# A change to a kernel

A Trainium2 kernel in Tile for eight cores. Each change is traced through the code before it is run; then its result is given, and at the end why.

## The inputs

From the reference program:

~~~python
D_MODEL = 1024
BATCH = 1
SEQ = 1024
DEPTH = 1
D_MIX = D_MODEL
D_A = D_MIX // 2
D_B = D_MIX - D_A
HEADS_A = 4
HEAD_DIM_A = D_A // HEADS_A
HEADS_B = 8
CHUNK = 128
CONV_B_WIDTH = 31
D_FF = 2816
CONV_F_WIDTH = 3
D_IN = 2 * D_A + 2 * D_B
LN_EPS = 1e-5
DEEPNORM_ALPHA = (2.0 * DEPTH) ** 0.25
DEEPNORM_BETA = (8.0 * DEPTH) ** -0.25
kernel_name = "hybrid_sgu_conformer_convffn_deepnorm"
_first_inputs = setup_float32
_narrow_inputs = setup_float32
~~~

The reference program's inputs, by name, type and shape, before any split over the cores:

~~~text
x: bfloat16 [1, 1024, 1024]
w_in: bfloat16 [1024, 2048]
b_in: bfloat16 [2048]
ln_a_g: bfloat16 [4, 128]
ln_a_b: bfloat16 [4, 128]
w_spatial: bfloat16 [4, 128, 128]
b_spatial: bfloat16 [4, 128]
conv_b_w: bfloat16 [31, 512]
conv_b_b: bfloat16 [512]
ln_b_g: bfloat16 [512]
ln_b_b: bfloat16 [512]
w_out: bfloat16 [1024, 1024]
b_out: bfloat16 [1024]
ln1_g: bfloat16 [1024]
ln1_b: bfloat16 [1024]
w_up: bfloat16 [1024, 5632]
conv_f_w: bfloat16 [3, 5632]
conv_f_b: bfloat16 [5632]
w_down: bfloat16 [2816, 1024]
ln2_g: bfloat16 [1024]
ln2_b: bfloat16 [1024]
~~~

## The kernel

This version passes the check below.

~~~python
import numpy as np
import ml_dtypes
import concourse.bass as bass
import concourse.tile as tile
from contextlib import ExitStack
from concourse import mybir
from concourse.libnrt import PhysicalAddress, logical_to_physical_core_id
from concourse.kernels.custom_comms.operand import get_peer_info
BF = mybir.dt.bfloat16
F32 = mybir.dt.float32
ALU = mybir.AluOpType
ACTF = mybir.ActivationFunctionType
ALPHA = 2.0 ** 0.25
EPS = 1e-5
G8 = [list(range(8))]
DFF = 2816
FF = 352
FFB = [(0, 128), (128, 128), (256, 96)]
RT2 = 0.7071067811865476
SHARD8 = ("core_a", "core_b", "hbm")
def input_shard_spec():
    return {"w_down": (SHARD8, None), "x": (None, SHARD8, None)}
def _consts():
    bf = ml_dtypes.bfloat16
    eye = np.eye(128, dtype=np.float32)
    hi = np.float32(np.float32(ALPHA).astype(bf))
    lo = np.float32(np.float32(ALPHA - float(hi)).astype(bf))
    tri = np.triu(np.ones((128, 128), np.float32))
    sel = np.zeros((128, 2, 32), np.float32)
    comb = np.zeros((128, 128), np.float32)
    for p in range(128):
        for s in range(2):
            sel[p, s, 16 * s + p % 16] = 1.0
        comb[p, p % 32::32] = 0.25
    dm = np.tile(np.eye(32, dtype=np.float32), (4, 1))
    pm = np.zeros((128, 4, 36), np.float32)
    for i in range(4):
        for s in range(31):
            pm[s, i, 30 - s + i] = 1.0
    early = np.concatenate([eye, dm, pm.reshape(128, 144)], axis=1)
    rest = np.concatenate([hi * eye, lo * eye, tri, comb, sel.reshape(128, 64)], axis=1)
    return early.astype(bf), rest.astype(bf)
class _InOrder:
    def __init__(self, tc, eng):
        self._tc, self._eng = tc, eng
    def __getattr__(self, name):
        fn = getattr(self._eng, name)
        def call(*a, **k):
            ins = fn(*a, **k)
            self._tc.keep_in_program_order(ins)
            return ins
        return call
def kernel(tc, ins, outs):
    nc = tc.nc
    full = lambda h: h[tuple(slice(None) for _ in h.shape)]
    ins = {k: full(v) for k, v in ins.items()}
    outf = full(outs[0]).flatten_outer_dims()
    x = ins["x"].flatten_outer_dims()
    eye_c, rest_c = _consts()
    eye_d = nc.inline_tensor(eye_c, name="eyed")
    rest_d = nc.inline_tensor(rest_c, name="restd")
    T, V, A, G, S = (_InOrder(tc, e) for e in (nc.tensor, nc.vector, nc.scalar, nc.gpsimd, nc.sync))
    with ExitStack() as st:
        P = st.enter_context(tc.tile_pool(name="p", bufs=1))
        W2 = st.enter_context(tc.tile_pool(name="w2", bufs=3))
        PS = st.enter_context(tc.tile_pool(name="ps", bufs=8, space=bass.MemoryType.PSUM))
        def bank(dt=F32):
            return PS.tile([128, 512 if dt == F32 else 1024], dt, tag="b", name="bank")
        def sb(shape, dt=BF, name=None, tag=None):
            return P.tile(shape, dt, name=name, tag=tag or name)
        xin = [sb([128, n], BF, f"xin{i}") for i, n in enumerate((2048, 2048, 2048, 2048))]
        x1all = [sb([128, 8, n], BF, f"x1all{i}") for i, n in enumerate((128, 128, 256, 256, 256))]
        parts = [sb([128, 1024], BF, f"part{i}") for i in range(8)]
        gall = sb([128, 8, 2, 256], BF, "gall")
        gath = [gall] + [t[:].rearrange("p (n f) -> p n f", n=8) for t in xin[:3]]
        rybt = sb([128, 8, 64], BF, "rybt")
        ryat = sb([128, 8, 64], BF, "ryat")
        xs = sb([128, 1024], BF, "xs")
        S.dma_start(out=xs[:], in_=x[:, :])
        early = sb([128, 304], BF, "early")
        ident, dmask, perm = early[:, 0:128], early[:, 128:160], early[:31, 160:304]
        A.dma_start(out=early[:], in_=eye_d[:, :])
        pid = nc.partition_id()
        hv = pid % 2
        head = pid // 2
        cc = st.enter_context(tc.collective(
            replica_groups=G8,
            shared_outs=[t[:] for t in xin + x1all + parts + [gall, rybt, ryat]],
            sems=26))
        sems = list(cc.sems)
        S_X, S_CB, S_YA, S_X1, S_PT, S_G = 0, 5, 7, 8, 13, 21
        def send(dst, src, sem, wait=None, **kw):
            inc = cc.remote_dma_broadcast_einops(dst, src, remote_sem=sems[sem], **kw)
            tc.keep_in_program_order(cc.last_trigger)
            cc.wait_inc(sems[sem], inc, acquire=[dst if wait is None else wait])
        w_in = ins["w_in"].rearrange("(k p) n -> p k n", p=128)
        wzb = sb([128, 8, 2, 64], BF, "wzb")
        for ag in (1, 0):
            S.dma_start(out=wzb[:, :, ag, :], in_=w_in[:, :, bass.ds(pid * 64 + 1024 + 512 * ag, 64)])
        wv = [sb([128, 4, 128], BF, f"wv{i}") for i in range(2)]
        load_wv = lambda i: S.dma_start(out=wv[i][:], in_=w_in[:, 4 * i:4 * i + 4, bass.ds(head * 128 + 512, 128)])
        load_wv(0)
        zz = sb([128, 512], BF, "zz")
        V.memset(zz[:], 0.0)
        ones = sb([1, 512], BF, "ones")
        V.memset(ones[:], 1.0)
        bi = ins["b_in"].rearrange("(q c) -> q c", c=512).rearrange("(o q) c -> o q c", o=1)
        bag = sb([1, 2, 64], BF, "bag")
        A.dma_start(out=bag[:], in_=bi[:, 2:4, bass.ds(pid * 64, 64)])
        tp = sb([31, 64], BF, "tp")
        G.dma_start(out=tp[:], in_=ins["conv_b_w"][:, bass.ds(pid * 64, 64)])
        buv = sb([1, 2, 128], BF, "buv")
        A.dma_start(out=buv[:], in_=bi[:, 0:2, bass.ds(head * 128, 128)])
        dsc = sb([1, 8], F32, "dsc")
        V.memset(dsc[:], 0.0)
        A.activation(dsc[:, 0:4], dsc[:, 4:8], ACTF.Sigmoid)
        mhalf = sb([128, 4], F32, "mhalf")
        V.memset(mhalf[:], -0.5)
        yb = sb([128, 2, 264], BF, "yb")
        V.memset(yb[:, :, 0:8], 0.0)
        def dummy(n):
            d = bank()
            for _ in range(n):
                T.matmul(d[:], zz[:, 0:128], zz[:], start=True, stop=True)
        PC = [(0, 2), (2, 2), (4, 2), (6, 2)]
        where = {k: (i, k - k0) for i, (k0, n) in enumerate(PC) for k in range(k0, k0 + n)}
        for i, (k0, n) in enumerate(PC):
            b = bank(BF)
            for q in range(n):
                T.transpose(b[:, q * 128:(q + 1) * 128], xs[:, (k0 + q) * 128:(k0 + q + 1) * 128], ident)
            xsT = sb([128, n * 128], BF, f"xsT{i}")
            V.tensor_copy(xsT[:], b[:, 0:n * 128])
            send(xin[i][:].rearrange("p (r f) -> p r f", r=8), xsT[:], S_X + i, wait=xin[i][:],
                 repeat="R p f -> S p R f")
        V.tensor_copy(wv[1][0:1, 0, 0:1], xsT[0:1, 0:1])
        load_wv(1)
        wu = sb([128, 8, 128], BF, "wu")
        S.dma_start(out=wu[:], in_=w_in[:, :, bass.ds(head * 128, 128)])
        wsn = sb([128, 128], BF, "wsn")
        S.dma_start(out=wsn[:], in_=ins["w_spatial"][bass.ds(head, 1), :, :].rearrange("o t s -> t (o s)"))
        rest = sb([128, 576], BF, "rest")
        ahi, alo, tri, comb = (rest[:, i * 128:(i + 1) * 128] for i in range(4))
        sel = rest[:, 512:576]
        S.dma_start(out=rest[:], in_=rest_d[:, :])
        wo = [sb([128, 4, 1024], BF, f"wo{i}") for i in range(2)]
        def load_wo(i, h):
            S.dma_start(out=wo[i][:, 2 * h:2 * h + 2, :], in_=w_out_v[:, 4 * i + 2 * h:4 * i + 2 * h + 2, :])
        w_out_v = ins["w_out"].rearrange("(k p) n -> p k n", p=128)
        load_wo(1, 0)
        load_wo(1, 1)
        for r in range(2):
            V.memset(gall[:, :, r, :], 0.0)
        eps2 = sb([1, 1], F32, "eps2")
        V.memset(eps2[:], EPS / (ALPHA * ALPHA))
        one2 = sb([1, 128], F32, "one2")
        V.memset(one2[:], 1.0)
        pg, pa, pv, pu = bank(), bank(), bank(), bank()
        W = [sb([128, 36, 32], BF, f"W{g}") for g in range(2)]
        def bias_zb():
            for ag, ps in ((1, pg), (0, pa)):
                for grp in range(2):
                    for i in range(4):
                        T.matmul(ps[32 * i:32 * i + 32, grp * 256:(grp + 1) * 256], bag[:, ag, grp * 32:(grp + 1) * 32],
                                 ones[:, 0:256], start=False, stop=False, skip_group_check=True,
                                 tile_position=(0, 32 * i))
        def conv_taps():
            b = bank()
            for g in range(2):
                for i in range(4):
                    T.matmul(b[32 * i:32 * i + 32, g * 64:g * 64 + 36], tp[:, g * 32:(g + 1) * 32],
                             perm[:, i * 36:(i + 1) * 36], start=(g == 0), stop=True, skip_group_check=True,
                             tile_position=(0, 32 * i))
            Vt = sb([128, 2, 36], BF, "Vt")
            V.tensor_copy(Vt[:], b[:, 0:128].rearrange("p (g r) -> p g r", g=2)[:, :, 0:36])
            for g in range(2):
                V.tensor_tensor(W[g][:], Vt[:, g, :].unsqueeze(2).broadcast_to([128, 36, 32]),
                                dmask.unsqueeze(1).broadcast_to([128, 36, 32]), ALU.mult)
        dummy(6)
        def blk(k):
            i, q = where[k]
            return xin[i], q * 128, PC[i][1] * 128
        def mm_zb(k):
            t, o, w = blk(k)
            xt = t[:].rearrange("p (r f) -> p r f", r=8)
            for ag, ps in ((1, pg), (0, pa)):
                for grp in range(2):
                    for i in range(4):
                        T.matmul(ps[32 * i:32 * i + 32, grp * 256:(grp + 1) * 256],
                                 wzb[:, k, ag, grp * 32:(grp + 1) * 32], xt[:, :, o + i:o + 128:4],
                                 start=(k == 0 and grp == 0), stop=(k == 7), skip_group_check=True,
                                 tile_position=(0, 32 * i))
        def mm_v(k):
            t, o, w = blk(k)
            for c in range(4):
                T.matmul(pv[:, c * 128:(c + 1) * 128], t[:, bass.ds(hv * (4 * w) + (c * w + o), 128)],
                         wv[k // 4][:, k % 4, :], start=(k == 0 and c == 0), stop=(k == 7), skip_group_check=True)
        def mm_u(k):
            t, o, w = blk(k)
            xt = t[:].rearrange("p (r f) -> p r f", r=8)
            T.matmul(pu[:], wu[:, k, :], xt[:, bass.ds(hv * 4, 4), o:o + 128],
                     start=(k == 0), stop=False, skip_group_check=True)
        mm_zb(0)
        mm_zb(1)
        bias_zb()
        mm_v(0)
        mm_v(1)
        conv_taps()
        mm_zb(2)
        mm_zb(3)
        for c in range(4):
            T.matmul(pv[:, c * 128:(c + 1) * 128], ones[:, 0:128], buv[:, 1, :], start=False, stop=False,
                     skip_group_check=True)
        mm_v(2)
        mm_zb(4)
        mm_zb(5)
        mm_v(3)
        mm_zb(6)
        mm_zb(7)
        for k in range(4, 8):
            mm_v(k)
        w_up = ins["w_up"].rearrange("(k p) n -> p k n", p=128)
        wup = [sb([128, 8, FF], BF, f"wup{i}") for i in range(2)]
        wd = [sb([128, 1024], BF, f"wd{i}") for i in range(3)]
        g2b = sb([128, 2, 256], BF, "g2b")
        def load_up():
            for h in range(2):
                for i in range(2):
                    S.dma_start(out=wup[i][:, 4 * h:4 * h + 4, :],
                                in_=w_up[:, 4 * h:4 * h + 4, bass.ds(pid * FF + i * DFF, FF)])
        def load_down():
            for i, (o, n) in enumerate(FFB):
                S.dma_start(out=wd[i][:n, :], in_=ins["w_down"][o:o + n, :])
            for i, nm in enumerate(("ln2_g", "ln2_b")):
                for c in range(4):
                    S.dma_start(out=g2b[32 * c:32 * c + 32, i, :],
                                in_=ins[nm][256 * c:256 * c + 256].partition_broadcast(32))
        rcb = sb([1, 2, 4, 32], BF, "rcb")
        src = ins["conv_b_b"].rearrange("(o c) -> o c", o=1)[:, bass.ds(pid * 64, 64)].rearrange("o (g c) -> o g c", g=2)
        G.dma_start(out=rcb[:], in_=src.unsqueeze(2).broadcast_to([1, 2, 4, 32]))
        gab = sb([128, 2, 128], BF, "gab")
        for i, nm in enumerate(("ln_a_g", "ln_a_b")):
            G.dma_start(out=gab[:, i, :], in_=ins[nm][bass.ds(head, 1), :].broadcast_to([128, 128]))
        rbs = sb([1, 128], BF, "rbs")
        G.dma_start(out=rbs[:], in_=ins["b_spatial"][bass.ds(head, 1), :])
        rbo = sb([1, 1024], BF, "rbo")
        G.dma_start(out=rbo[:], in_=ins["b_out"].rearrange("(o c) -> o c", o=1))
        gbb = sb([128, 512], BF, "gbb")
        G.dma_start(out=gbb[:], in_=ins["ln_b_g"].partition_broadcast(128))
        rlb = sb([1, 512], BF, "rlb")
        G.dma_start(out=rlb[:], in_=ins["ln_b_b"].rearrange("(o c) -> o c", o=1))
        xoT = sb([128, 8, 128], BF, "xoT")
        vr = sb([16, 128], BF, "vr")
        fr = sb([4, 2, FF], BF, "fr")
        G.dma_start(out=vr[0:8, :], in_=ins["ln1_g"].rearrange("(r c) -> r c", c=128))
        G.dma_start(out=vr[8:16, :], in_=ins["ln1_b"].rearrange("(r c) -> r c", c=128))
        G.dma_start(out=fr[0:3, :, :], in_=ins["conv_f_w"].rearrange("j (g c) -> j g c", g=2)[:, :, bass.ds(pid * FF, FF)])
        G.dma_start(out=fr[3:4, :, :], in_=ins["conv_f_b"].rearrange("(o g c) -> o g c", o=1, g=2)[:, :, bass.ds(pid * FF, FF)])
        for k in range(8):
            t, o, w = blk(k)
            for h in range(2):
                G.tensor_copy(xoT[:, k, 64 * h:64 * h + 64],
                              t[:, bass.ds(head * w + hv * 64 + (h * 4 * w + o), 64)])
        sg = sb([128, 2, 256], F32, "sg")
        cs = [sb([128, 4, 64], BF, f"cs{hh}") for hh in range(2)]
        pg3, pa3 = (p[:].rearrange("p (g m) -> p g m", g=2) for p in (pg, pa))
        for hh in range(2):
            ms = slice(128 * hh, 128 * hh + 128)
            A.activation(sg[:, :, ms], pg3[:, :, ms], ACTF.Sigmoid)
            V.tensor_tensor(yb[:, :, 8 + 128 * hh:136 + 128 * hh], pa3[:, :, ms], sg[:, :, ms], ALU.mult)
        ev = sb([128, 512], F32, "ev")
        A.activation(ev[:], pv[:], ACTF.Erf, scale=RT2)
        def conv_b(hh):
            pc = bank()
            T.matmul(pc[:, 0:256], ones[:, 0:128], rcb[:].rearrange("o g j c -> o (g j c)"), start=True, stop=False,
                     skip_group_check=True)
            for g in range(2):
                for e in range(9):
                    o0 = 128 * hh + 8 - e
                    T.matmul(pc[:, g * 128:(g + 1) * 128], yb[:, g, o0:o0 + 128],
                             W[g][:, 4 * e:4 * e + 4, :].rearrange("p j c -> p (j c)"),
                             start=False, stop=(e == 8), skip_group_check=True)
            A.copy(cs[hh][:].rearrange("q j (g c) -> q g j c", g=2),
                   pc[:, 0:256].rearrange("q (g j c) -> q g j c", g=2, j=4))
            send(rybt[64 * hh:64 * hh + 64, :, :], cs[hh][:], S_CB + hh,
                 rearrange="R (S m) j c -> S (m j) R c", sizes={"m": 16})
        conv_b(0)
        vg = sb([128, 4, 128], F32, "vg")
        V.scalar_tensor_tensor(vg[:].rearrange("p h d -> p (h d)"), ev[:], 1.0, pv[:], ALU.add, ALU.mult)
        s6 = sb([128, 4, 6], F32, "s6a")
        mva = sb([128, 4, 2], F32, "mva")
        for c in range(4):
            V.bn_stats(s6[:, c, :], vg[:, c, :])
        for c in range(4):
            V.bn_aggr(mva[:, c, :], s6[:, c, :])
        ra = sb([128, 4], F32, "ra")
        V.tensor_scalar(ra[:], mva[:, :, 1], 4 * EPS, None, ALU.add)
        G.tensor_tensor(ra[:], ra[:], mhalf[:], ALU.pow)
        conv_b(1)
        A.copy(wo[0][0:1, 0, 0:1], cs[1][0:1, 0, 0:1])
        load_wo(0, 0)
        load_wo(0, 1)
        vm = sb([128, 4, 128], BF, "vm")
        for c in range(4):
            V.scalar_tensor_tensor(vm[:, c, :], vg[:, c, :], mva[:, c, 0:1], gab[:, 0, :], ALU.subtract, ALU.mult)
        wsT = sb([128, 128], BF, "wsT")
        b = bank(BF)
        T.transpose(b[:, 0:128], wsn[:], ident)
        V.tensor_tensor(wsT[:], b[:, 0:128], tri, ALU.mult)
        for k in range(8):
            mm_u(k)
        T.matmul(pu[:], buv[:, 0, :], ones[:], start=False, stop=True, skip_group_check=True)
        uT = sb([128, 512], BF, "uT")
        A.activation(uT[:], pu[:], ACTF.Gelu)
        A.activation(dsc[:, 0:4], dsc[:, 4:8], ACTF.Silu)
        psv = bank()
        psv3 = psv[:].rearrange("p (c t) -> p c t", c=4)
        T.matmul(psv3, ones[:, 0:128], rbs[:].unsqueeze(1).broadcast_to([1, 4, 128]), start=True, stop=False,
                 skip_group_check=True)
        T.matmul(psv3, gab[:, 1, :], wsT[:].unsqueeze(1).broadcast_to([128, 4, 128]), start=False, stop=False,
                 skip_group_check=True)
        wsr = sb([128, 4, 128], BF, "wsr")
        for c in range(4):
            V.tensor_scalar(wsr[:, c, :], wsT[:], ra[:, c:c + 1], None, ALU.mult)
            T.matmul(psv[:, c * 128:(c + 1) * 128], vm[:, c, :], wsr[:, c, :], start=False, stop=True,
                     skip_group_check=True)
        ybf = rybt[:].rearrange("p r c -> p (r c)")
        s6 = W2.tile([128, 6], F32, name="s6b")
        mv = W2.tile([128, 2], F32, name="mvb")
        rb = W2.tile([128, 1], F32, name="rb")
        V.bn_stats(s6[:], ybf)
        V.bn_aggr(mv[:], s6[:])
        V.tensor_scalar(rb[:], mv[:, 1:2], EPS, None, ALU.add)
        G.tensor_tensor(rb[:], rb[:], mhalf[:, 0:1], ALU.pow)
        cm = sb([128, 512], BF, "cm")
        V.scalar_tensor_tensor(cm[:], ybf, mv[:, 0:1], gbb[:], ALU.subtract, ALU.mult)
        cn = sb([128, 512], BF, "cn")
        V.tensor_scalar(cn[:], cm[:], rb[:], None, ALU.mult)
        ya = sb([128, 512], BF, "ya")
        V.tensor_tensor(ya[:], uT[:], psv[:], ALU.mult)
        send(ryat[:], ya[:], S_YA, rearrange="R p (S t) -> S p R t", sizes={"t": 64})
        V.tensor_copy(wup[0][0:1, 0, 0:1], ya[0:1, 0:1])
        load_up()
        po = [bank(), bank()]
        for hf in range(2):
            T.matmul(po[hf][:], ones[:, 0:128], rbo[:, hf * 512:(hf + 1) * 512], start=True, stop=False,
                     skip_group_check=True)
            for q in range(4):
                k = hf * 4 + q
                for a in (ahi, alo):
                    T.matmul(po[hf][:, q * 128:(q + 1) * 128], xoT[:, k, :], a,
                             start=False, stop=False, skip_group_check=True)
        pb = bank()
        for bk in range(4):
            T.matmul(pb[:, bk * 128:(bk + 1) * 128], rlb[:, bk * 128:(bk + 1) * 128], ones[:, 0:128],
                     start=(bk == 0), stop=False, skip_group_check=True)
        yaT = ryat[:].rearrange("p (h f) t -> p h (f t)", h=4)
        b = bank(BF)
        T.transpose(b[:, 0:16], vr[:], ident[:16, :16])
        vT = sb([128, 16], F32, "vT")
        fT = sb([128, 6, 4], F32, "fT")
        b2 = bank(BF)
        for gv in range(2):
            for q, (o, n) in enumerate(FFB):
                i = gv * 3 + q
                T.transpose(b2[:n, i * 4:i * 4 + 4], fr[:, gv, o:o + n], ident[:4, :4])
        V.tensor_copy(vT[:], b[:, 0:16])
        V.tensor_copy(fT[:96, :, :], b2[:96, 0:24].rearrange("p (i j) -> p i j", j=4))
        for i in (0, 3):
            V.tensor_copy(fT[96:128, i:i + 2, :], b2[96:128, i * 4:i * 4 + 8].rearrange("p (i j) -> p i j", j=4))
        for bk in range(4):
            T.matmul(pb[:, bk * 128:(bk + 1) * 128], cn[:, bk * 128:(bk + 1) * 128], ident, start=False, stop=True,
                     skip_group_check=True)
        yT = sb([128, 512], BF, "yT")
        A.activation(yT[:], pb[:], ACTF.Silu)
        for hf in range(2):
            for k in range(4):
                T.matmul(po[hf][:], yT[:, k * 128:(k + 1) * 128], wo[1][:, k, hf * 512:hf * 512 + 512],
                         start=False, stop=False, skip_group_check=True)
        quarters = [(0, 0, 512), (1, 0, 256), (1, 256, 512)]
        for hf, c0, c1 in quarters:
            for k in range(4):
                T.matmul(po[hf][:, c0:c1], yaT[:, k, :], wo[0][:, k, hf * 512 + c0:hf * 512 + c1],
                         start=False, stop=(k == 3), skip_group_check=True)
        s12 = W2.tile([128, 3, 6], F32, name="s12")
        for i, (hf, c0, c1) in enumerate(quarters):
            V.bn_stats(s12[:, i, :], po[hf][:, c0:c1])
        mv = W2.tile([128, 2], F32, name="mv1")
        r1 = W2.tile([128, 1], F32, name="r1")
        nb = W2.tile([128, 1], F32, name="nb")
        V.bn_aggr(mv[:], s12[:].rearrange("p a b -> p (a b)"))
        V.tensor_scalar(r1[:], mv[:, 1:2], EPS, None, ALU.add)
        G.tensor_tensor(r1[:], r1[:], mhalf[:, 0:1], ALU.pow)
        V.scalar_tensor_tensor(nb[:], mv[:, 0:1], -1.0, r1[:], ALU.mult, ALU.mult)
        xn = sb([128, 1024], BF, "xn")
        dummy(4)
        X1P = [(0, 1), (1, 1), (2, 2), (4, 2), (6, 2)]
        x1s = [sb([128, n * 128], BF, f"x1s{i}") for i, (k0, n) in enumerate(X1P)]
        x1w = {k: (i, (k - k0) * 128) for i, (k0, n) in enumerate(X1P) for k in range(k0, k0 + n)}
        def norm(i, c0, c1):
            src = po[c0 // 512][:, c0 % 512:(c1 - 1) % 512 + 1]
            if i in (1, 3, 4):
                A.activation(xn[:, c0:c1], src, ACTF.Identity, bias=nb[:], scale=r1[:])
            else:
                V.tensor_scalar(xn[:, c0:c1], src, mv[:, 0:1], r1[:], ALU.subtract, ALU.mult)
        norm(0, 0, 128)
        norm(1, 128, 256)
        for i, (k0, n) in enumerate(X1P):
            b = bank(BF)
            for q in range(n):
                k = k0 + q
                T.transpose(b[:, q * 128:(q + 1) * 128], xn[:, k * 128:(k + 1) * 128], ident)
            for q in range(n):
                k = k0 + q
                cl = slice(q * 128, (q + 1) * 128)
                if k % 2 == 0:
                    V.tensor_scalar(x1s[i][:, cl], b[:, cl], vT[:, k:k + 1], vT[:, 8 + k:9 + k], ALU.mult, ALU.add)
                else:
                    A.activation(x1s[i][:, cl], b[:, cl], ACTF.Identity, bias=vT[:, 8 + k:9 + k], scale=vT[:, k:k + 1])
            send(x1all[i][:], x1s[i][:], S_X1 + i, repeat="R p f -> S p R f")
            if i < 3:
                norm(i + 2, 256 * (i + 1), 256 * (i + 2))
        V.tensor_copy(wd[0][0:1, 0:1], x1s[4][0:1, 0:1])
        load_down()
        cbf = sb([128, 128], F32, "cbf")
        G.tensor_copy(cbf[:], comb)
        ncbf = sb([128, 128], F32, "ncbf")
        G.tensor_scalar(ncbf[:], comb, -1.0, None, ALU.mult)
        dummy(8)
        gTb = sb([128, 6, 512], BF, "gTb")
        gT = [[gTb[:, h * 3 + b, :] for b in range(3)] for h in range(2)]
        hbig = [sb([128, 6, 514], BF, f"hbig{i}") for i in range(2)]
        V.memset(hbig[0][:, :, 0:2], 0.0)
        def up_mm(ps, gv, b, hf, k):
            o, n = FFB[b]
            i, c = x1w[k]
            T.matmul(ps[:n, :], wup[gv][:, k, o:o + n], x1all[i][:, :, c + hf * 64:c + hf * 64 + 64],
                     start=(k == 0), stop=(k == 7))
        def evac(ps, gv, b, hf):
            n = FFB[b][1]
            c = gv * 3 + b
            h = hbig[hf][:, c, :]
            A.copy(h[:n, 2:514], ps[:n, :])
            t = W2.tile([128, 512], BF, name=f"t0{gv}")
            G.tensor_scalar(t[:n, :], h[:n, 2:514], fT[:n, c, 2:3], fT[:n, c, 3:4], ALU.mult, ALU.add)
            if hf == 1:
                A.copy(h[:n, 0:2], hbig[0][:n, c, 512:514])
            return t
        def taps(t, gv, b, hf):
            n = FFB[b][1]
            c = gv * 3 + b
            h = hbig[hf][:, c, :]
            t1 = W2.tile([128, 512], BF, name="t1")
            V.scalar_tensor_tensor(t1[:n, :], h[:n, 1:513], fT[:n, c, 1:2], t[:n, :], ALU.mult, ALU.add)
            t2 = W2.tile([128, 512], BF, name=f"t2{gv}")
            V.scalar_tensor_tensor(t2[:n, :], h[:n, 0:512], fT[:n, c, 0:1], t1[:n, :], ALU.mult, ALU.add)
            return t2
        def silu(tg, b):
            n = FFB[b][1]
            s = W2.tile([128, 512], BF, name="sl")
            A.activation(s[:n, :], tg[:n, :], ACTF.Silu)
            return s
        def gate(s, tv, b, hf):
            n = FFB[b][1]
            rr = "p (r s t) -> p s r t"
            V.tensor_tensor(gT[hf][b][:n, :].rearrange("p (s r t) -> p s r t", s=4, r=8),
                            s[:n, :].rearrange(rr, r=8, s=4), tv[:n, :].rearrange(rr, r=8, s=4), ALU.mult)
        def down_mm(hf, s, bs, pp):
            for b in bs:
                o, n = FFB[b]
                for c in range(2):
                    T.matmul(pp[c][:], gT[hf][b][:n, s * 128:(s + 1) * 128], wd[b][:n, c * 512:(c + 1) * 512],
                             start=(b == 0), stop=(b == 2))
        def down_out(hf, s, pp, engs):
            sl = hf * 4 + s
            sd = W2.tile([128, 1024], BF, name="sd")
            for c in range(2):
                if engs[c] == "a":
                    A.mul(sd[:, c * 512:(c + 1) * 512], pp[c][:], 1.0 / ALPHA)
                else:
                    V.tensor_scalar(sd[:, c * 512:(c + 1) * 512], pp[c][:], 1.0 / ALPHA, None, ALU.mult)
            send(parts[sl][:], sd[:], S_PT + sl, rearrange="R (S t) c -> S (R t) c", sizes={"t": 16})
        RND = [(0, 0, 2), (0, 2, 2), (1, 0, 2), (1, 2, 1), (1, 3, 1)]
        def fin_res(r):
            hf, s0, n = RND[r]
            pf = bank()
            for kk in range(2):
                for c in range(4):
                    i, o = x1w[2 * c + kk]
                    o += hf * 64 + 32 * (s0 // 2)
                    T.matmul(pf[32 * c:32 * c + 32, kk * 128:(kk + 1) * 128], x1s[i][:, o:o + 32], ident,
                             start=(kk == 0), stop=False, skip_group_check=True, tile_position=(0, 32 * c))
            T.matmul(pf[:, 257:258], one2[:], eps2[:], start=False, stop=False, skip_group_check=True)
            return pf
        def fin_sum(r, pf):
            hf, s0, n = RND[r]
            for s in range(s0, s0 + n):
                for c in range(4):
                    T.matmul(pf[32 * c:32 * c + 32, 0:256], sel[:, 32 * (s % 2):32 * (s % 2) + 32],
                             parts[hf * 4 + s][:, 256 * c:256 * c + 256],
                             start=False, stop=(s == s0 + n - 1), skip_group_check=True, tile_position=(0, 32 * c))
        def fin_stats(r, pf):
            s6 = W2.tile([128, 6], F32, name="s6f")
            mv = W2.tile([128, 2], F32, name="mvf")
            V.bn_stats(s6[:], pf[:, 0:256])
            V.bn_aggr(mv[:], s6[:])
            V.scalar_tensor_tensor(mv[:, 1:2], mv[:, 0:1], mv[:, 0:1], mv[:, 1:2], ALU.mult, ALU.add)
            return mv
        def fin_comb(pf, mv):
            T.matmul(pf[:, 256:258], cbf[:], mv[:], start=False, stop=True, skip_group_check=True)
            T.matmul(pf[:, 258:259], ncbf[:], mv[:, 0:1], start=False, stop=True, skip_group_check=True)
        def fin_var(pf):
            m = W2.tile([128, 1], F32, name="mf")
            V.tensor_scalar(m[:], pf[:, 256:257], pf[:, 258:259], pf[:, 257:258], ALU.mult, ALU.add)
            G.tensor_tensor(m[:], m[:], mhalf[:, 0:1], ALU.pow)
            o1 = W2.tile([128, 256], F32, name="o1")
            V.scalar_tensor_tensor(o1[:], pf[:, 0:256], pf[:, 256:257], g2b[:, 0, :], ALU.subtract, ALU.mult)
            return m, o1
        def fin_o(o, m, o1):
            V.scalar_tensor_tensor(o, o1[:], m[:], g2b[:, 1, :], ALU.mult, ALU.add)
        def store(r, src):
            hf, s0, n = RND[r]
            dst = outf[hf * 512:(hf + 1) * 512, :].rearrange("(n q r) (c f) -> q c r n f", n=8, q=2, c=4)
            r0 = 16 * (s0 % 2)
            for c in range(4):
                p = 32 * c + r0
                (S if c % 2 == 0 else A).dma_start(out=dst[s0 // 2, c, r0:r0 + 16 * n], in_=src[p:p + 16 * n])
        def gather_p2p(i, o):
            g = gath[i]
            for arm in tc.SwitchCoreId([mybir.EngineType.Pool], n=128):
                me = arm.logical % 8
                to = PhysicalAddress.from_phys(logical_to_physical_core_id(arm.logical - me, 0), node_id=arm.node_id_4)
                mask = get_peer_info(arm.pa, to).peer_dma_mask
                cc.remote_dma(g[:, me], o, remote_sem=sems[S_G + i], pid=to.pnc, routing_id=to.rid,
                              dma_engine_mask=mask)
                if me == 0:
                    n = 0
                    for p in range(8):
                        pp = PhysicalAddress.from_phys(logical_to_physical_core_id(arm.logical + p, 0), node_id=arm.node_id_4)
                        n += bin(get_peer_info(pp, to).peer_dma_mask).count("1")
                    cc.wait_inc(sems[S_G + i], n, acquire=[g[:]])
        banks = {(gv, b): bank() for b in range(3) for gv in range(2)}
        for k in range(8):
            for b in range(3):
                for gv in range(2):
                    up_mm(banks[gv, b], gv, b, 0, k)
        pend = None
        def flush():
            nonlocal pend
            if pend is not None:
                tg, tv, b, hf = pend
                gate(silu(tg, b), tv, b, hf)
                pend = None
        def block(b, hf, pss):
            nonlocal pend
            t0 = [evac(pss[gv], gv, b, hf) for gv in range(2)]
            t2 = [taps(t0[gv], gv, b, hf) for gv in range(2)]
            flush()
            pend = (t2[0], t2[1], b, hf)
        def up_h1(b):
            pss = [bank(), bank()]
            for gv in range(2):
                for k in range(8):
                    up_mm(pss[gv], gv, b, 1, k)
            return pss
        block(0, 0, [banks[0, 0], banks[1, 0]])
        block(1, 0, [banks[0, 1], banks[1, 1]])
        p0 = up_h1(0)
        block(2, 0, [banks[0, 2], banks[1, 2]])
        p1 = up_h1(1)
        block(0, 1, p0)
        p2 = up_h1(2)
        block(1, 1, p1)
        def down(hf, s, engs):
            pp = [bank(), bank()]
            down_mm(hf, s, range(3), pp)
            down_out(hf, s, pp, engs)
        block(2, 1, p2)
        down(0, 0, "aa")
        flush()
        down(0, 1, "aa")
        down(0, 2, "aa")
        down(0, 3, "aa")
        pp0, pp1 = [bank(), bank()], [bank(), bank()]
        down_mm(1, 0, (0, 1), pp0)
        down_mm(1, 1, (0, 1), pp1)
        f0 = fin_res(0)
        f1 = fin_res(1)
        down_mm(1, 0, (2,), pp0)
        down_out(1, 0, pp0, "aa")
        down_mm(1, 1, (2,), pp1)
        down_out(1, 1, pp1, "aa")
        fin_sum(0, f0)
        m0 = fin_stats(0, f0)
        fin_sum(1, f1)
        m1 = fin_stats(1, f1)
        pp2 = [bank(), bank()]
        down_mm(1, 2, range(3), pp2)
        down_out(1, 2, pp2, "aa")
        fin_comb(f0, m0)
        v0 = fin_var(f0)
        pp3 = [bank(), bank()]
        down_mm(1, 3, range(3), pp3)
        fin_comb(f1, m1)
        v1 = fin_var(f1)
        oo = sb([128, 2, 256], BF, "oo")
        fin_o(oo[:, 0, :], *v0)
        down_out(1, 3, pp3, "av")
        fin_o(oo[:, 1, :], *v1)
        gather_p2p(0, oo[:])
        o_r = [sb([128, 256], BF, f"o{i}") for i in range(3)]
        f2 = fin_res(2)
        f3 = fin_res(3)
        f4 = fin_res(4)
        fin_sum(2, f2)
        m2 = fin_stats(2, f2)
        fin_sum(3, f3)
        m3 = fin_stats(3, f3)
        fin_comb(f2, m2)
        v2 = fin_var(f2)
        fin_comb(f3, m3)
        v3 = fin_var(f3)
        fin_o(o_r[0][:], *v2)
        gather_p2p(1, o_r[0][:])
        fin_sum(4, f4)
        m4 = fin_stats(4, f4)
        fin_o(o_r[1][:], *v3)
        gather_p2p(2, o_r[1][:])
        fin_comb(f4, m4)
        v4 = fin_var(f4)
        fin_o(o_r[2][:], *v4)
        gather_p2p(3, o_r[2][:])
        store(0, gall[:, :, 0, :])
        store(1, gall[:, :, 1, :])
        for i in range(3):
            store(2 + i, gath[1 + i])
~~~

## The check

Each version is built for the chip and then run in the instruction-level simulator with its race detector on. The run must end, and the outputs must be finite and agree with the reference within bounds. A version can fail by a data race, a semaphore race, a deadlock, NaN or inf, wrong values, a read of memory that it has not written, or a refusal by the build. The simulator fills memory that was never written with NaN and refuses most reads of bytes that still belong to an earlier tile. Tile gives a tile its slot at its first write; tiles of one tag take their slots in the order in which the code first writes them, while other ready work may be reordered; a deadlock over slots is found when the kernel is built.

## Change 1, to the kernel above

~~~diff
--- before.py
+++ after.py
@@ -71,8 +71,7 @@
         xin = [sb([128, n], BF, f"xin{i}") for i, n in enumerate((2048, 2048, 2048, 2048))]
         x1all = [sb([128, 8, n], BF, f"x1all{i}") for i, n in enumerate((128, 128, 256, 256, 256))]
         parts = [sb([128, 1024], BF, f"part{i}") for i in range(8)]
-        gall = sb([128, 8, 2, 256], BF, "gall")
-        gath = [gall] + [t[:].rearrange("p (n f) -> p n f", n=8) for t in xin[:3]]
+        gath = [nc.dram_tensor(f"gath{i}", [8, 64 if i == 0 else 32, 1024], BF)[:, :, :] for i in range(4)]
         rybt = sb([128, 8, 64], BF, "rybt")
         ryat = sb([128, 8, 64], BF, "ryat")
         xs = sb([128, 1024], BF, "xs")
@@ -85,7 +84,7 @@
         head = pid // 2
         cc = st.enter_context(tc.collective(
             replica_groups=G8,
-            shared_outs=[t[:] for t in xin + x1all + parts + [gall, rybt, ryat]],
+            shared_outs=[t[:] for t in xin + x1all + parts + [rybt, ryat]] + gath,
             sems=26))
         sems = list(cc.sems)
         S_X, S_CB, S_YA, S_X1, S_PT, S_G = 0, 5, 7, 8, 13, 21
@@ -148,8 +147,6 @@
         w_out_v = ins["w_out"].rearrange("(k p) n -> p k n", p=128)
         load_wo(1, 0)
         load_wo(1, 1)
-        for r in range(2):
-            V.memset(gall[:, :, r, :], 0.0)
         eps2 = sb([1, 1], F32, "eps2")
         V.memset(eps2[:], EPS / (ALPHA * ALPHA))
         one2 = sb([1, 128], F32, "one2")
@@ -341,7 +338,8 @@
         V.tensor_copy(wup[0][0:1, 0, 0:1], ya[0:1, 0:1])
         load_up()
         po = [bank(), bank()]
-        for hf in range(2):
+        pb = bank()
+        def residual(hf):
             T.matmul(po[hf][:], ones[:, 0:128], rbo[:, hf * 512:(hf + 1) * 512], start=True, stop=False,
                      skip_group_check=True)
             for q in range(4):
@@ -349,33 +347,35 @@
                 for a in (ahi, alo):
                     T.matmul(po[hf][:, q * 128:(q + 1) * 128], xoT[:, k, :], a,
                              start=False, stop=False, skip_group_check=True)
-        pb = bank()
         for bk in range(4):
             T.matmul(pb[:, bk * 128:(bk + 1) * 128], rlb[:, bk * 128:(bk + 1) * 128], ones[:, 0:128],
                      start=(bk == 0), stop=False, skip_group_check=True)
+        residual(0)
+        for bk in range(4):
+            T.matmul(pb[:, bk * 128:(bk + 1) * 128], cn[:, bk * 128:(bk + 1) * 128], ident, start=False, stop=True,
+                     skip_group_check=True)
+        yT = sb([128, 512], BF, "yT")
+        for h in range(2):
+            A.activation(yT[:, 256 * h:256 * h + 256], pb[:, 256 * h:256 * h + 256], ACTF.Silu)
+        residual(1)
         yaT = ryat[:].rearrange("p (h f) t -> p h (f t)", h=4)
         b = bank(BF)
         T.transpose(b[:, 0:16], vr[:], ident[:16, :16])
         vT = sb([128, 16], F32, "vT")
         fT = sb([128, 6, 4], F32, "fT")
-        b2 = bank(BF)
-        for gv in range(2):
-            for q, (o, n) in enumerate(FFB):
-                i = gv * 3 + q
-                T.transpose(b2[:n, i * 4:i * 4 + 4], fr[:, gv, o:o + n], ident[:4, :4])
+        b2 = bank()
+        for i, gv, o, n, p in ((0, 0, 0, 128, 0), (1, 0, 128, 128, 0), (3, 1, 0, 128, 0), (4, 1, 128, 128, 0),
+                               (2, 1, 256, 64, 0), (2, 0, 256, 64, 64),
+                               (5, 0, 320, 32, 0), (5, 0, 320, 32, 32), (5, 1, 320, 32, 64), (5, 1, 320, 32, 96)):
+            T.matmul(b2[p:p + n, i * 4:i * 4 + 4], fr[:, gv, o:o + n], ident[:4, :4], start=(i == 0), stop=True,
+                     skip_group_check=True, tile_position=(0, p))
         V.tensor_copy(vT[:], b[:, 0:16])
-        V.tensor_copy(fT[:96, :, :], b2[:96, 0:24].rearrange("p (i j) -> p i j", j=4))
-        for i in (0, 3):
-            V.tensor_copy(fT[96:128, i:i + 2, :], b2[96:128, i * 4:i * 4 + 8].rearrange("p (i j) -> p i j", j=4))
-        for bk in range(4):
-            T.matmul(pb[:, bk * 128:(bk + 1) * 128], cn[:, bk * 128:(bk + 1) * 128], ident, start=False, stop=True,
-                     skip_group_check=True)
-        yT = sb([128, 512], BF, "yT")
-        A.activation(yT[:], pb[:], ACTF.Silu)
-        for hf in range(2):
-            for k in range(4):
-                T.matmul(po[hf][:], yT[:, k * 128:(k + 1) * 128], wo[1][:, k, hf * 512:hf * 512 + 512],
-                         start=False, stop=False, skip_group_check=True)
+        V.tensor_copy(fT[:].rearrange("p i j -> p (i j)"), b2[:, 0:24])
+        for kp in range(2):
+            for hf in range(2):
+                for k in (2 * kp, 2 * kp + 1):
+                    T.matmul(po[hf][:], yT[:, k * 128:(k + 1) * 128], wo[1][:, k, hf * 512:hf * 512 + 512],
+                             start=False, stop=False, skip_group_check=True)
         quarters = [(0, 0, 512), (1, 0, 256), (1, 256, 512)]
         for hf, c0, c1 in quarters:
             for k in range(4):
@@ -392,7 +392,7 @@
         G.tensor_tensor(r1[:], r1[:], mhalf[:, 0:1], ALU.pow)
         V.scalar_tensor_tensor(nb[:], mv[:, 0:1], -1.0, r1[:], ALU.mult, ALU.mult)
         xn = sb([128, 1024], BF, "xn")
-        dummy(4)
+        dummy(7)
         X1P = [(0, 1), (1, 1), (2, 2), (4, 2), (6, 2)]
         x1s = [sb([128, n * 128], BF, f"x1s{i}") for i, (k0, n) in enumerate(X1P)]
         x1w = {k: (i, (k - k0) * 128) for i, (k0, n) in enumerate(X1P) for k in range(k0, k0 + n)}
@@ -417,53 +417,57 @@
                 else:
                     A.activation(x1s[i][:, cl], b[:, cl], ACTF.Identity, bias=vT[:, 8 + k:9 + k], scale=vT[:, k:k + 1])
             send(x1all[i][:], x1s[i][:], S_X1 + i, repeat="R p f -> S p R f")
+            dummy(2 if i < 4 else 0)
             if i < 3:
                 norm(i + 2, 256 * (i + 1), 256 * (i + 2))
         V.tensor_copy(wd[0][0:1, 0:1], x1s[4][0:1, 0:1])
         load_down()
+        for i in range(4):
+            rows = gath[i].rearrange("n r c -> (n r) c")
+            for r in range(0, rows.shape[0], 128):
+                S.dma_start(out=rows[r:r + 128, :].rearrange("p (h c) -> p h c", h=2),
+                            in_=zz[:].unsqueeze(1).broadcast_to([128, 2, 512]))
         cbf = sb([128, 128], F32, "cbf")
         G.tensor_copy(cbf[:], comb)
         ncbf = sb([128, 128], F32, "ncbf")
         G.tensor_scalar(ncbf[:], comb, -1.0, None, ALU.mult)
-        dummy(8)
         gTb = sb([128, 6, 512], BF, "gTb")
         gT = [[gTb[:, h * 3 + b, :] for b in range(3)] for h in range(2)]
         hbig = [sb([128, 6, 514], BF, f"hbig{i}") for i in range(2)]
         V.memset(hbig[0][:, :, 0:2], 0.0)
-        def up_mm(ps, gv, b, hf, k):
-            o, n = FFB[b]
+        def up_mm(ps, parts_, hf, k):
             i, c = x1w[k]
-            T.matmul(ps[:n, :], wup[gv][:, k, o:o + n], x1all[i][:, :, c + hf * 64:c + hf * 64 + 64],
-                     start=(k == 0), stop=(k == 7))
-        def evac(ps, gv, b, hf):
-            n = FFB[b][1]
-            c = gv * 3 + b
+            for p, gv, o, n, h in parts_:
+                h = hf if h is None else h
+                T.matmul(ps[p:p + n, :], wup[gv][:, k, o:o + n], x1all[i][:, :, c + h * 64:c + h * 64 + 64],
+                         start=(k == 0), stop=(k == 7), skip_group_check=True,
+                         tile_position=(0, p) if n < 128 else None)
+        BLK = {0: [(0, 0, 0, 128, None)], 1: [(0, 0, 128, 128, None)],
+               3: [(0, 1, 0, 128, None)], 4: [(0, 1, 128, 128, None)],
+               2: [(0, 1, 256, 64, None), (64, 0, 256, 64, None)],
+               5: [(0, 0, 320, 32, 0), (32, 0, 320, 32, 1), (64, 1, 320, 32, 0), (96, 1, 320, 32, 1)]}
+        def evac(ps, c, hf):
             h = hbig[hf][:, c, :]
-            A.copy(h[:n, 2:514], ps[:n, :])
-            t = W2.tile([128, 512], BF, name=f"t0{gv}")
-            G.tensor_scalar(t[:n, :], h[:n, 2:514], fT[:n, c, 2:3], fT[:n, c, 3:4], ALU.mult, ALU.add)
-            if hf == 1:
-                A.copy(h[:n, 0:2], hbig[0][:n, c, 512:514])
+            A.copy(h[:, 2:514], ps[:])
+            t = W2.tile([128, 512], BF, name=f"t0{c // 3}")
+            G.tensor_scalar(t[:], h[:, 2:514], fT[:, c, 2:3], fT[:, c, 3:4], ALU.mult, ALU.add)
+            if c == 5:
+                for p in (0, 64):
+                    A.copy(h[p + 32:p + 64, 0:2], h[p:p + 32, 512:514])
+            elif hf == 1:
+                A.copy(h[:, 0:2], hbig[0][:, c, 512:514])
             return t
-        def taps(t, gv, b, hf):
-            n = FFB[b][1]
-            c = gv * 3 + b
+        def taps(t, c, hf):
             h = hbig[hf][:, c, :]
             t1 = W2.tile([128, 512], BF, name="t1")
-            V.scalar_tensor_tensor(t1[:n, :], h[:n, 1:513], fT[:n, c, 1:2], t[:n, :], ALU.mult, ALU.add)
-            t2 = W2.tile([128, 512], BF, name=f"t2{gv}")
-            V.scalar_tensor_tensor(t2[:n, :], h[:n, 0:512], fT[:n, c, 0:1], t1[:n, :], ALU.mult, ALU.add)
+            V.scalar_tensor_tensor(t1[:], h[:, 1:513], fT[:, c, 1:2], t[:], ALU.mult, ALU.add)
+            t2 = W2.tile([128, 512], BF, name=f"t2{c // 3}")
+            V.scalar_tensor_tensor(t2[:], h[:, 0:512], fT[:, c, 0:1], t1[:], ALU.mult, ALU.add)
             return t2
-        def silu(tg, b):
-            n = FFB[b][1]
-            s = W2.tile([128, 512], BF, name="sl")
-            A.activation(s[:n, :], tg[:n, :], ACTF.Silu)
-            return s
-        def gate(s, tv, b, hf):
-            n = FFB[b][1]
+        def gate(dst, s, tv):
             rr = "p (r s t) -> p s r t"
-            V.tensor_tensor(gT[hf][b][:n, :].rearrange("p (s r t) -> p s r t", s=4, r=8),
-                            s[:n, :].rearrange(rr, r=8, s=4), tv[:n, :].rearrange(rr, r=8, s=4), ALU.mult)
+            V.tensor_tensor(dst.rearrange("p (s r t) -> p s r t", s=4, r=8),
+                            s.rearrange(rr, r=8, s=4), tv.rearrange(rr, r=8, s=4), ALU.mult)
         def down_mm(hf, s, bs, pp):
             for b in bs:
                 o, n = FFB[b]
@@ -517,96 +521,105 @@
             return m, o1
         def fin_o(o, m, o1):
             V.scalar_tensor_tensor(o, o1[:], m[:], g2b[:, 1, :], ALU.mult, ALU.add)
-        def store(r, src):
-            hf, s0, n = RND[r]
-            dst = outf[hf * 512:(hf + 1) * 512, :].rearrange("(n q r) (c f) -> q c r n f", n=8, q=2, c=4)
-            r0 = 16 * (s0 % 2)
-            for c in range(4):
-                p = 32 * c + r0
-                (S if c % 2 == 0 else A).dma_start(out=dst[s0 // 2, c, r0:r0 + 16 * n], in_=src[p:p + 16 * n])
+        def store(i):
+            if i == 0:
+                S.dma_start(out=outf[0:512, :].rearrange("(n r) c -> n r c", n=8), in_=gath[0])
+            else:
+                hf, s0, n = RND[i + 1]
+                dst = outf[hf * 512:(hf + 1) * 512, :].rearrange("(n r) c -> n r c", n=8)
+                r0 = 16 * (s0 % 2)
+                S.dma_start(out=dst[:, 16 * s0:16 * (s0 + n), :], in_=gath[i][:, r0:r0 + 16 * n, :])
         def gather_p2p(i, o):
             g = gath[i]
             for arm in tc.SwitchCoreId([mybir.EngineType.Pool], n=128):
                 me = arm.logical % 8
                 to = PhysicalAddress.from_phys(logical_to_physical_core_id(arm.logical - me, 0), node_id=arm.node_id_4)
                 mask = get_peer_info(arm.pa, to).peer_dma_mask
-                cc.remote_dma(g[:, me], o, remote_sem=sems[S_G + i], pid=to.pnc, routing_id=to.rid,
-                              dma_engine_mask=mask)
+                dst = g[me].rearrange("(q r) (c f) -> c r q f", r=32, c=4)
+                cc.remote_dma(dst, o, remote_sem=sems[S_G + i], pid=to.pnc, routing_id=to.rid, dma_engine_mask=mask)
                 if me == 0:
                     n = 0
                     for p in range(8):
                         pp = PhysicalAddress.from_phys(logical_to_physical_core_id(arm.logical + p, 0), node_id=arm.node_id_4)
                         n += bin(get_peer_info(pp, to).peer_dma_mask).count("1")
-                    cc.wait_inc(sems[S_G + i], n, acquire=[g[:]])
-        banks = {(gv, b): bank() for b in range(3) for gv in range(2)}
-        for k in range(8):
-            for b in range(3):
-                for gv in range(2):
-                    up_mm(banks[gv, b], gv, b, 0, k)
-        pend = None
+                    cc.wait_inc(sems[S_G + i], n, acquire=[g])
+        pend = []
         def flush():
-            nonlocal pend
-            if pend is not None:
-                tg, tv, b, hf = pend
-                gate(silu(tg, b), tv, b, hf)
-                pend = None
-        def block(b, hf, pss):
-            nonlocal pend
-            t0 = [evac(pss[gv], gv, b, hf) for gv in range(2)]
-            t2 = [taps(t0[gv], gv, b, hf) for gv in range(2)]
+            for f in pend:
+                f()
+            pend.clear()
+        def later(f):
             flush()
-            pend = (t2[0], t2[1], b, hf)
-        def up_h1(b):
-            pss = [bank(), bank()]
-            for gv in range(2):
-                for k in range(8):
-                    up_mm(pss[gv], gv, b, 1, k)
+            pend.append(f)
+        def pair(b, hf, pss):
+            t0 = [evac(pss[i], b + 3 * i, hf) for i in range(2)]
+            t2 = [taps(t0[i], b + 3 * i, hf) for i in range(2)]
+            def fin():
+                s = W2.tile([128, 512], BF, name="sl")
+                A.activation(s[:], t2[0][:], ACTF.Silu)
+                gate(gT[hf][b], s[:], t2[1][:])
+            later(fin)
+        def packed(c, hf, ps):
+            t2 = taps(evac(ps, c, hf), c, hf)
+            def fin():
+                s = W2.tile([128, 512], BF, name="sl")
+                if c == 2:
+                    A.activation(s[0:64, :], t2[64:128, :], ACTF.Silu)
+                    gate(gT[hf][2][0:64], s[0:64, :], t2[0:64, :])
+                else:
+                    A.activation(s[64:128, :], t2[0:64, :], ACTF.Silu)
+                    gate(gT[0][2][64:96], s[64:96, :], t2[64:96, :])
+                    gate(gT[1][2][64:96], s[96:128, :], t2[96:128, :])
+            later(fin)
+        def up(cs_, hf, ks=range(8), pss=None):
+            pss = [bank() for _ in cs_] if pss is None else pss
+            for c, ps in zip(cs_, pss):
+                for k in ks:
+                    up_mm(ps, BLK[c], hf, k)
             return pss
-        block(0, 0, [banks[0, 0], banks[1, 0]])
-        block(1, 0, [banks[0, 1], banks[1, 1]])
-        p0 = up_h1(0)
-        block(2, 0, [banks[0, 2], banks[1, 2]])
-        p1 = up_h1(1)
-        block(0, 1, p0)
-        p2 = up_h1(2)
-        block(1, 1, p1)
+        p4 = [bank() for _ in range(4)]
+        for k in range(6):
+            up((0, 3, 1, 4), 0, (k,), p4)
+        up((0, 3, 1, 4), 0, (6, 7), p4)
+        px = up((2,), 0)
+        pair(0, 0, p4[0:2])
+        pr = up((5,), 0)
+        pair(1, 0, p4[2:4])
+        q0 = up((0, 3), 1)
+        packed(2, 0, px[0])
+        packed(5, 0, pr[0])
+        q1 = up((1, 4), 1)
+        pair(0, 1, q0)
+        qx = up((2,), 1)
+        pair(1, 1, q1)
+        packed(2, 1, qx[0])
         def down(hf, s, engs):
             pp = [bank(), bank()]
             down_mm(hf, s, range(3), pp)
             down_out(hf, s, pp, engs)
-        block(2, 1, p2)
         down(0, 0, "aa")
+        down(0, 1, "aa")
         flush()
-        down(0, 1, "aa")
         down(0, 2, "aa")
         down(0, 3, "aa")
-        pp0, pp1 = [bank(), bank()], [bank(), bank()]
-        down_mm(1, 0, (0, 1), pp0)
-        down_mm(1, 1, (0, 1), pp1)
+        down(1, 0, "aa")
         f0 = fin_res(0)
-        f1 = fin_res(1)
-        down_mm(1, 0, (2,), pp0)
-        down_out(1, 0, pp0, "aa")
-        down_mm(1, 1, (2,), pp1)
-        down_out(1, 1, pp1, "aa")
         fin_sum(0, f0)
         m0 = fin_stats(0, f0)
+        down(1, 1, "aa")
+        fin_comb(f0, m0)
+        v0 = fin_var(f0)
+        f1 = fin_res(1)
         fin_sum(1, f1)
         m1 = fin_stats(1, f1)
-        pp2 = [bank(), bank()]
-        down_mm(1, 2, range(3), pp2)
-        down_out(1, 2, pp2, "aa")
-        fin_comb(f0, m0)
-        v0 = fin_var(f0)
-        pp3 = [bank(), bank()]
-        down_mm(1, 3, range(3), pp3)
+        oo = sb([128, 2, 256], BF, "oo")
+        fin_o(oo[:, 0, :], *v0)
+        down(1, 2, "aa")
         fin_comb(f1, m1)
         v1 = fin_var(f1)
-        oo = sb([128, 2, 256], BF, "oo")
-        fin_o(oo[:, 0, :], *v0)
-        down_out(1, 3, pp3, "av")
         fin_o(oo[:, 1, :], *v1)
         gather_p2p(0, oo[:])
+        down(1, 3, "av")
         o_r = [sb([128, 256], BF, f"o{i}") for i in range(3)]
         f2 = fin_res(2)
         f3 = fin_res(3)
@@ -629,7 +642,5 @@
         v4 = fin_var(f4)
         fin_o(o_r[2][:], *v4)
         gather_p2p(3, o_r[2][:])
-        store(0, gall[:, :, 0, :])
-        store(1, gall[:, :, 1, :])
-        for i in range(3):
-            store(2 + i, gath[1 + i])
+        for i in range(4):
+            store(i)
~~~

### Trace

1. Hunks in order.
 - `gall` goes; `gath` becomes four DRAM tensors, [8,64,1024] then three of [8,32,1024], and these replace `gall` in `shared_outs`.
 - The `gall` memset is removed.
 - `residual(hf)` is split out; `pb` matmuls are interleaved; `yT` is made in halves; the `wo[1]` loop runs in k pairs.
 - `fT` comes from ten matmuls into a float32 `b2`, not from transposes.
 - `dummy(7)`, `dummy(2 if i < 4 else 0)`; `dummy(8)` is removed.
 - Ten SP DMAs zero `gath` from `zz`.
 - `up_mm`, `evac`, `taps`, `gate` take packed blocks: c=2 holds two 64-row pieces, c=5 holds four 32-row pieces.
 - `store` becomes DRAM to DRAM on SP; `gather_p2p` writes `g[me]` rearranged to [c, r, q, f].
 - The schedule of up, down and fin changes, with `pend` a list.

2. `po` and `pb`. Is any accumulation begun twice or late? `pb` gets `start=(bk == 0)` from the `rlb` matmuls, then `cn` adds with start false. `residual(0)` starts `po[0]`, and `residual(1)` starts `po[1]` with a full 512-column matmul ahead of every `yT` matmul. The k pairs (0,1), (2,3) visit both `hf`, so each of the eight products still occurs once. Each `yT` half covers exactly two k values: 0:256 for k 0 and 1, 256:512 for 2 and 3. The stop flags are in `quarters`, unchanged. Closed.

3. `fT` matmuls. `b2[p:p+n, i*4:i*4+4]` takes `fr[:, gv, o:o+n]` ([4,n]) as stationary and `ident[:4,:4]` as moving, so the result is the transpose in float32, exact for bf16 values. Does the single start reach all ten? The first entry has i=0, n=128, p=0, and it clears the bits of the whole bank in all four quadrants, as the Trainium skill states in its PSUM page. Later entries: i=1, 3, 4 cover 128 rows; i=2 covers rows 0:64 and 64:128 at columns 8:12; i=5 covers four quadrants at columns 20:24. Every quadrant and column pair is written once, so each is an overwrite. Column tiles 0, 64 for 64 rows and 0, 32, 64, 96 for 32 rows match the output start partitions. All 24 columns by 128 rows exist before `V.tensor_copy(fT...)` reads them. Closed.

4. Packed up blocks. `BLK[2]`: rows 0:64 are gv 1, ff 256..319; rows 64:128 are gv 0. `fT` i=2 has `(2, 1, 256, 64, 0)` and `(2, 0, 256, 64, 64)`: the same. `BLK[5]`: gv 0 with halves 0, 1, then gv 1 with halves 0, 1; `fT` i=5 has gv 0, 0, 1, 1. The moving slice is [128,8,64], 512 columns, one bank. Each piece uses start at k=0 in its own quadrants, so does one piece's start clear another's bits? Pieces own disjoint quadrants, and the clearing region is per quadrant. Closed.

5. History columns. For c=5, `A.copy(h[p+32:p+64, 0:2], h[p:p+32, 512:514])` with p=0 and 64 moves half 0's last two tokens to half 1's rows. Rows 0:32 and 64:96 keep zero from `V.memset(hbig[0][:, :, 0:2], 0.0)`. For c=0..4 and hf=1, the copy comes from `hbig[0]`, filled earlier in program order. `hbig[1][:, 5]` is unused. Starts at 0, 32, 64, 96 are quadrant starts. Closed.

6. Gates. c=2: silu of `t2[64:128]` (gv 0) into `s[0:64]`, times `t2[0:64]` into `gT[hf][2][0:64]`. c=5: silu of `t2[0:64]` into `s[64:128]`; rows 64:96 go to half 0, rows 96:128 to `gT[1][2][64:96]`. Both DVE inputs share a starting quadrant in each call, so the two-quadrant hang does not arise. `wd[2]` rows 0:64 are ff 256..319 and 64:96 are 320..351, as placed. Only written rows of `s` are read. Closed.

7. Is each `gT` written before use? Flush order: pair(1,0) flushes (0,0); packed(2,0) flushes (1,0); packed(5,0) flushes packed 2; pair(0,1) flushes packed 5; pair(1,1) flushes (0,1); packed(2,1) flushes (1,1). The remaining packed(2,1) is flushed after `down(0, 1)`. `down(0, s)` needs half 0 only; `down(1, 0)` follows the flush. Closed.

8. PSUM slots, tag `b`, 8. Up: p4 takes 4, px 1, pr 1, q0 2: eight. q1 needs two slots of `p4[0:2]`, freed by the ACT copies of pair(0,0), which depend only on earlier matmuls. qx then takes one freed by pair(1,0), and the downs follow. W2 tags with 3 slots: at most the pending and the current `t2` are held, and flush precedes the next reuse. Late: f0 with two for a down, f1 with two, then f2, f3, f4 and pp: under 8. `dummy(0)` makes a tile never written; it claims no slot, as slots come at the first write. No cycle.

9. Cross-core order. `fin_sum(0)` needs parts 0 and 1, `fin_sum(1)` parts 2 and 3: all sent by `down(0, 3)` at the latest, before `fin_res(0)`. `gather_p2p(0)` now precedes `down(1, 3)`. If core 0's Pool waited there, would it block part 7 needed by peers? Peers' first gather needs only parts 0..3, already sent, so it completes. Rounds 2 to 4 come after `down(1, 3)` everywhere. Closed.

10. `gath` contents. Zeroing: 512 rows give r=0, 128, 256, 384; 256 rows give r=0, 128; source [128,2,512] with a zero step, destination of the same shape, all bytes covered. Non-leader cores therefore store zeros, not unwritten memory. On core 0, can zeroing fall after a remote write? The zeroing comes before every `gather_p2p` in the code, and the tensors are in `shared_outs`, as `xin` was when it was reused as a gather destination, so the destination's readiness covers earlier local accesses. That mechanism is not printed for DRAM tensors; it is the open point.

11. Gather mapping. `g[me]` [64,1024] becomes [4,32,2,256]; `oo` is [128,2,256] with partition 32c+r, so element order agrees. For i≥1 it is [4,32,1,256] against [128,256]. Is a differing rank legal? The `cs` send already maps 16 partitions by 4 by 64 onto 64 partitions by 64 through the einops form, in the same element order. The source keeps partitions in dim 0, so the SBUF partition rule holds. The outermost 4 may confine the transfer to 4 engines; does the expected `n` fall? On the Pool path the Trainium skill's DMA page says all 16 engines post, whatever the shape. How a restricting mask acts is not printed, but `n` still counts the same masks.

12. Stores. `store(0)`: row n*64+32q+r, as the old `(n q r)`. i=1: rows 0:32; i=2: destination 32:48 from 0:16; i=3: destination 48:64 from 16:32, agreeing with `sel`'s parity. `acquire=[g]` covers all of the DRAM tensor on core 0 before SP reads it. SBUF use falls by 8 KiB for `gall`.

13. Weighing. No fault follows from the printed lines. The riskiest new access is the remote write to DRAM `gath` against the local zeroing and the final read. It is closed by `shared_outs=... + gath` and `cc.wait_inc(sems[S_G + i], n, acquire=[g])`, with the builder's treatment of DRAM operands as the residue. The forecast is a pass; a refusal or a race at `gath` is the next likeliest result.

Verdict before the run: it passes the check (chance of passing: 70 in 100).

### Result

The version failed with a data race.

~~~text
concourse.bass_interp.WorkerRaceCondition: Worker process crashed during simulation: 1 (exit code 1)
Worker 1 raised bass_rust.RaceCondition: Multi-core race on gath0: prior op issued by core 0, current op issued by core 0 (detected on core 0)
WRITE(gath0) without proper synchronization with prior op WRITE(gath0) that updates DMAHW6_88 to 64, but this WRITE only waited on DMAHW6_88 >= 48. The prior op is SDMA packets on HWDGE queue of SP (qSPDynamicHW) engines 0,1,2,3,4,5,6,7,8,9,10,11,12,13,14,15 (#27 on engine 0).
Prior Instruction I-732 :  SP DMACopy wait:S[DMAHW6_88]>=48 out=[dt.bfloat16@gath0_set:[[512, 256], [1, 1], [1, 512]]] in=[dt.bfloat16@zz_142_set:[[512, 128], [0, 2], [1, 512]]] queue=qSPDynamicHW mode=Copy oob_is_err=True cce_op=AluOpType.bypass single_packet=False ant_dge_precooked=False  update:S[DMAHW6_88]+=16 layer=timed_kernel
Current Instruction I-1154 :  PL RemoteDMAHostgenTriggerAnt wait:S[monotonic_255]>=R[Pool_monotonic_255_cnt] out=[dt.bfloat16@gath0_set:[[256, 4], [1024, 32], [32768, 2], [1, 256]]] in=[dt.bfloat16@oo_1126_set:[[512, 128], [1, 512]]] local_sem_update=SyncUpdate(sync_type='semaphore', id=127, ant_name='DMAHOSTGEN0_88', update_mode='sem-add-imm', update_value=16, update_reg=None) dma_engine_masks=[65535] alu_ops=[0] n_srcs=[1] n_dsts=[1] dst_core_ids=[4] dst_routing_ids=[0] dst_write_sems=[122] dst_write_sem_names=['collective_21_88'] src_core_ids=[256] src_read_sems=[256] src_read_sem_names=['' [cut]
Prior Instruction Traceback:
File "kernel.py", line 428, in kernel
S.dma_start(out=rows[r:r + 128, :].rearrange("p (h c) -> p h c", h=2),
File "kernel.py", line 49, in call
ins = fn(*a, **k)
Current Instruction Traceback:
File "kernel.py", line 621, in kernel
gather_p2p
~~~

## Trying a fix

On core 0, SP's DMA I-732 zeroes part of `gath0` from `zz` and takes `DMAHW6_88` from 48 to 64. Pool's I-1154, the gather from `oo`, writes `gath0` with 48 the most it is ordered after, so the zeros may land last. The change replaced the early Vector `memset` of `gall`, which lay ahead of later work on the same queue, by ten `S.dma_start` calls whose completion no producer of a send needs; `shared_outs` did not supply that wait, contrary to step 10. All four `gath` tensors have the slip. A repair must order all ten completions before core 0's own gathers and before something the peers wait for. All ten read `zz`, so one Vector write of `zz` after the loop waits for each; the gates, part sends and final sums follow it.

~~~diff
--- before.py
+++ after.py
@@ -428,4 +428,5 @@
                 S.dma_start(out=rows[r:r + 128, :].rearrange("p (h c) -> p h c", h=2),
                             in_=zz[:].unsqueeze(1).broadcast_to([128, 2, 512]))
+        V.memset(zz[:], 0.0)
         cbf = sb([128, 128], F32, "cbf")
         G.tensor_copy(cbf[:], comb)
~~~

Vector waits for all ten zeroing DMAs, and its later gates feed the parts that every core needs before its first gather, so local and peer writes to `gath` follow the zeros. The value of `zz` stays zero, no printed matmul reads it later, and no space is added. The SP copies wait for nothing later on Vector, so no cycle arises. What remains is a second fault in the DRAM stores or in the gather counts that the first race hid. Chance of passing: 75 in 100.

The patched version passed the check.

The run confirms that one Vector write of `zz` after the loop closes the reported race and that no second fault shows; the patched version was not run on a chip. The order is real: the write waits for the completion of all ten DMAs. Vector's later work, from the `hbig` memset on, now waits for the zeroing, though none of that work itself reads or writes `gath`. All of the change stays.

## Why change 1 failed

The deciding rule comes from the Trainium skill's DMA page: only the full completion count shows that a DMA's data has landed. Being issued earlier gives no such order. Nor does `cc.wait_inc` with `acquire=[g]`: it declares that its semaphore will gain a count, holds no engine, and makes core 0's later reads and writes of `g` wait.

Before the change, `V.memset(gall[:, :, r, :], 0.0)` ran early on Vector, ahead of results that Pool and the part sends consume.

On a chip the zeroing, issued before the whole up and down phase, would be expected to have landed long before; no harm is shown, so only the checker objects.

The trace in hindsight. Step 10 went wrong: "so the destination's readiness covers earlier local accesses". It identified the right pair, then supposed a wait and called the missing mechanism an open point. Its "The zeroing comes before every `gather_p2p` in the code" is code order only. Step 13 repeated this by closing the access with `shared_outs` and `acquire=[g]`; the latter acts on later accesses.

Step 1 listed the removal of the `gall` memset, yet no step asked what ordering went with it. A search for a consumer of the zeroing would have found none before `store`. The patched version supplies one through the source of the DMAs, `zz`, not through `gath`.

To carry over. When an engine memset of a remote-write destination becomes a DMA zeroing, find the local instruction that waits for that DMA's full count and precedes this core's own remote write and the sends that release the peers. Here, listing the buffer in `shared_outs` and `acquire=` did not supply it.
